# A change to a kernel

A Trainium2 kernel in Tile. Each change is traced through the code before it is run; then its result is given, and at the end why.

## The inputs

From the reference program:

~~~python
D_MODEL = 1024
BATCH = 1
SEQ = 512
DEPTH = 1
SSM_GROUP = 16
SSM_WIDTH = D_MODEL // 2
SSM_GROUPS = SSM_WIDTH // SSM_GROUP
SSM_STATE = 64
CONV_WIDTH = D_MODEL
CONV_K = 3
D_FF = 4 * D_MODEL
NORM_EPS = 1e-6
DT_MIN = 1e-3
DT_MAX = 1e-1
SPLIT_SIZES = (SSM_WIDTH, CONV_WIDTH, CONV_WIDTH, CONV_WIDTH, D_MODEL, D_MODEL)
IN_COLS = sum(SPLIT_SIZES)
SPLIT_POINTS = tuple(int(v) for v in np.cumsum(SPLIT_SIZES)[:-1])
CTX_LEN = 256
GRID_W = 64
MIX_W = D_MODEL
F_W = MIX_W // 2
F_GROUPS = 4
F_GROUP_W = F_W // F_GROUPS
DN_W = MIX_W - F_W
DN_HEADS = 4
DK = DN_W // DN_HEADS
DV = DN_W // DN_HEADS
QK_W = DN_HEADS * DK
V_W = DN_HEADS * DV
CONV_CH = 2 * QK_W + V_W
W_IN = F_W + CONV_CH + V_W + 4 * DN_HEADS
CHUNK = 64
N_GROUPS = 4
EXPERTS_PER_GROUP = 8
N_EXPERTS = N_GROUPS * EXPERTS_PER_GROUP
TOP_K = 2
D_EXPERT = D_MODEL // 2
MOE_BLOCK = 128
EPS = 1e-6
_drawn_inputs = setup_inputs
def setup_inputs(seed=0):
    out = dict(first_inputs(seed))
    for name, value in second_inputs(seed + 1).items():
        if name != "x":
            out[name + "_2"] = value
    return out
def setup_inputs(seed=0):
    import zlib
    import numpy as np
    out = dict(_drawn_inputs(seed))
    spreads = {}
    factors = {'lam_re': 64.0,
     'lam_im': 30.208,
     'log_dt': 28.752,
     'ssm_b_re': 39.779,
     'ssm_b_im': 31.544,
     'ssm_c_re': 38.712,
     'ssm_c_im': 40.552,
     'conv_b': 4.546,
     'norm_mlp_g': 2.725,
     'ctx_2': 5.347,
     'c_ctx_2': 8.0,
     'b_mod_2': 4.131,
     'norm1_g_2': 7.313,
     'onorm_g_2': 8.0,
     'norm2_g_2': 4.418,
     'b_group_2': 8.0,
     'b_router_2': 25.938,
     'final_g_2': 8.456}
    for name, (base, spread) in spreads.items():
        noise = np.random.default_rng([zlib.crc32(name.encode()), seed]).standard_normal(out[name].shape)
        drawn = base * np.exp(spread * noise) if base else spread * noise
        out[name] = __import__('jax').numpy.asarray(drawn.astype(out[name].dtype))
    for name, factor in factors.items():
        out[name] = (out[name] * factor).astype(out[name].dtype)
    return out
~~~

## The kernel

This version passes the check below. Parts that the changes do not touch are left out, as marked.

~~~python
import math
import numpy as np
from contextlib import ExitStack
import concourse.bass as bass
from concourse import mybir
F32 = mybir.dt.float32
F32R = mybir.dt.float32r
BF16 = mybir.dt.bfloat16
I32 = mybir.dt.int32
AF = mybir.ActivationFunctionType
ALU = mybir.AluOpType
PSUM = bass.MemoryType.PSUM
P = 128
D = 1024
T = 512
KD = D // P
MAGIC = 1.5 * 2.0 ** 23
FILL = 1
NW = 12
INLINE = 3
def f(t):
    return t.bitcast(F32)
def consts_np():
# ... lines 24 to 30 left out
    same = (p[:, None] // 64) == (p[None, :] // 64)
# ... lines 32 to 42 left out
    parts["ab"] = np.tile(np.concatenate([np.arange(32) * 16, np.arange(16)]), (P, 1))
    parts["iota"] = np.tile(np.arange(T), (P, 1))
# ... lines 45 to 50 left out
    def cs(num, den):
        a = 2 * np.pi * ((num % den).astype(np.float64)) / den
        return np.cos(a).astype(f32), np.sin(a).astype(f32)
# ... lines 54 to 64 left out
CONSTS, COFF = consts_np()
class Kern:
    def __init__(self, tc, es, ins):
        self.tc, self.nc, self.es, self.ins = tc, tc.nc, es, ins
        self.n = 0
        self.fillers = []
    def nm(self, s):
        self.n += 1
        return f"{s}_{self.n}"
    def pool(self, name, bufs=1, space=None, es=None, **kw):
        es = es or self.es
        if space is None:
            return es.enter_context(self.tc.tile_pool(name=name, bufs=bufs, **kw))
        return es.enter_context(self.tc.tile_pool(name=name, bufs=bufs, space=space, **kw))
    def fill(self, n=1):
        for _ in range(n):
            while self.fillers:
                try:
                    next(self.fillers[0])
                    break
                except StopIteration:
                    self.fillers.pop(0)
    def drain_fillers(self):
        while self.fillers:
            self.fill()
    def weights(self, w, r0, kt, c0, cols):
        nc = self.nc
        W = self.wp.tile([P, 8, 256], F32, tag="w", bufs=2, name=self.nm("w"))
        nc.sync.dma_start(
            W[:, :kt, :cols], w[r0:r0 + kt * P, c0:c0 + cols].rearrange("(k p) c -> p k c", p=P))
        for c in range(0, cols, P):
            H = self.wp.tile([P, 8, P], F32R, tag="wh", bufs=2, name=self.nm("wh"))
            L = self.wp.tile([P, 8, P], F32R, tag="wl", bufs=2, name=self.nm("wl"))
            nc.scalar.copy(H[:, :kt], W[:, :kt, c:c + P])
            self.lsub.tensor_sub(L[:, :kt], W[:, :kt, c:c + P], f(H[:, :kt]))
            yield H, L
    def acc3(self, ps, H, L, aH, aL, kt, sl=slice(None)):
        nc = self.nc
        for k in range(kt):
            nc.tensor.matmul(ps, H[:, k], aH[:, k, sl], start=(k == 0), stop=False)
            nc.tensor.matmul(ps, H[:, k], aL[:, k, sl], start=False, stop=False)
        for k in range(kt):
            nc.tensor.matmul(ps, L[:, k], aH[:, k, sl], start=False, stop=(k == kt - 1))
    def dense(self, w, aH, aL, consume, c0, ncols, r0=0, kt=8, fill=0):
        m = 0
        for c in range(c0, c0 + ncols, 256):
            for H, L in self.weights(w, r0, kt, c, 256):
                ps = self.pp.tile([P, T], F32, tag="acc", bufs=3, name=self.nm("acc"))
                self.acc3(ps, H, L, aH, aL, kt)
                consume(m, ps)
                m += 1
                self.fill(fill)
    def split(self, src, H, L):
        self.nc.scalar.copy(H, src)
        self.nc.vector.tensor_sub(L, src, f(H))
    def rsqrt(self, out, v, w, q, scale, eps):
        V = self.nc.vector
        V.tensor_scalar(w, v, scale, eps, op0=ALU.mult, op1=ALU.add)
        V.tensor_scalar(out.bitcast(I32), w.bitcast(I32), -0.5, 1597463007.0, op0=ALU.mult, op1=ALU.add)
        for _ in range(3):
            V.tensor_mul(q, out, out)
            V.scalar_tensor_tensor(q, q, -0.5, w, op0=ALU.mult, op1=ALU.mult)
            V.scalar_tensor_tensor(out, q, 1.5, out, op0=ALU.add, op1=ALU.mult)
    def sums(self, out, sq, nt):
        for t in range(nt):
            self.nc.tensor.matmul(out[:, t:t + 1], sq[:, t * P:(t + 1) * P], self.ones[:, 0:1], start=True, stop=True,
                                  skip_group_check=True)
    def spread(self, ps, r, nt):
        nc = self.nc
        pt = self.pp.tile([P, T], F32, tag="tp", bufs=1, name=self.nm("tp"))
        nc.tensor.transpose(pt[:nt, :P], r, self.ident)
        rt = self.cp.tile([4, P], F32, tag="rt", bufs=2, name=self.nm("rt"))
        nc.vector.tensor_copy(rt[:nt], pt[:nt, :P])
        for t in range(nt):
            nc.tensor.matmul(ps[:, t * P:(t + 1) * P], self.ident[:nt, t:t + 1].broadcast_to([nt, P]), rt[:nt],
                             start=True, stop=True, skip_group_check=True)
    def small4(self, n=4):
        return [self.cp.tile([P, n], F32, tag=f"sm{n}{i}", bufs=2, name=self.nm("sm")) for i in range(3)]
    def exp_small(self, pool, out, x, shape, tag):
        nc = self.nc
        k = pool.tile(shape, F32, tag=tag + "k", name=self.nm("ek"))
        r = pool.tile(shape, F32, tag=tag + "r", name=self.nm("er"))
        x0 = pool.tile(shape, F32, tag=tag + "x", name=self.nm("ex"))
        ki = pool.tile(shape, I32, tag=tag + "i", name=self.nm("ei"))
# ... lines 149 to 166 left out
    def setup(self):
# ... lines 168 to 175 left out
        pk = self.cp.tile([P, ins["c_pack"].shape[1]], F32, name="pk")
        nc.scalar.dma_start(pk, ins["c_pack"])
        self.c = {k: pk[:, o:o + n] for k, (o, n) in COFF.items()}
        self.ident = self.c["ident"]
        self.ones = self.cp.tile([P, P], F32, name="ones")
# ... lines 181 to 183 left out
        rows = [("b_in", 44), ("norm_mix_g", 8), ("conv_b", 8), ("conv_w", 24), ("norm_mlp_g", 8),
                ("norm_final_g", 8), ("ssm_d", 4)]
        vr = tp.tile([P, P], F32, name="vr")
        nc.vector.memset(vr, 0.0)
        self.v = {}
        vt = self.cp.tile([P, P], F32, name="vt")
# ... lines 190 to 200 left out
        lr = tp.tile([32, P], F32, name="lr")
# ... lines 202 to 205 left out
        self.lam = self.cp.tile([P, 32], F32, name="lam")
        pt = self.pp.tile([P, T], F32, tag="tp", bufs=1, name=self.nm("tp"))
# ... lines 208 to 211 left out
        self.wr = self.cp.tile([P, 8, 36], F32, name="wr")
        self.br = self.cp.tile([P, 36], F32, name="br")
# ... lines 214 to 216 left out
    def transpose(self, out, in_, eng=None):
        nc = self.nc
        pt = self.pp.tile([P, T], F32, tag="tp", bufs=1, name=self.nm("tp"))
        nc.tensor.transpose(pt[:, :P], in_, self.ident)
        (eng or nc.vector).tensor_copy(out, pt[:, :P])
    def load_rows(self, ap, tag, pool=None):
        xt = (pool or self.ap_).tile([P, 4, D], F32, tag=tag, name=self.nm("xt"))
        for t in range(4):
            (self.nc.sync, self.nc.scalar)[t % 2].dma_start(xt[:, t], ap[t * P:(t + 1) * P, :])
        return xt
    def to_cols(self, xt, take):
        for k in range(KD):
            pt = self.pp.tile([P, T], F32, tag="acc", bufs=3, name=self.nm("acc"))
            for t in range(4):
                self.nc.tensor.transpose(pt[:, t * P:(t + 1) * P], xt[:, t, k * P:(k + 1) * P], self.ident)
            take(k, pt)
    def load_x(self, ap):
        nc = self.nc
        ss, rr, rw, rq = (self.cp.tile([P, 4], F32, name="x" + n) for n in ("ss", "rr", "rw", "rq"))
        xt = self.load_rows(ap, "D")
        for t in range(4):
            sq = self.a2.tile([P, D], F32, tag="F", name=f"sq{t}")
            nc.scalar.activation(sq, xt[:, t], AF.Square, accum_out=ss[:, t:t + 1])
        self.rsqrt(rr, ss, rw, rq, 1.0 / D, 1e-6)
        xn = self.ap_.tile([P, 4, D], F32, tag="E", name="xn")
# ... lines 242 to 244 left out
        def take(k, pt):
            nc.scalar.activation(self.aH[:, k], pt, AF.Copy, scale=g[:, k:k + 1])
            nc.vector.scalar_tensor_tensor(
                self.aL[:, k], pt, g[:, k:k + 1], f(self.aH[:, k]), op0=ALU.mult, op1=ALU.subtract)
        self.to_cols(xn, take)
    def s5_prep(self, kp, sp):
        nc, ins = self.nc, self.ins
        S = [P, 16]
        def t(tag):
            return sp.tile(S, F32, tag=tag, name=self.nm(tag))
# ... lines 255 to 260 left out
        V = nc.vector
# ... lines 262 to 308 left out
        ph = sp.tile(S, F32R, name="phh")
# ... lines 310 to 313 left out
        FS = [P, 16, 48]
        fa = kp.tile(FS, F32, name="fa")
        fb = sp.tile(FS, F32, name="fb")
# ... lines 317 to 322 left out
        self.fa, self.mag = fa, kp.tile(S, F32, name="magk")
        V.tensor_copy(self.mag, mag)
        bw = sp.tile([P, 2, 16, 16], F32, name="bw")
# ... lines 326 to 328 left out
        bd = sp.tile([P, 2, 16, 32], F32, name="bd")
        nc.gpsimd.memset(bd, 0.0)
        BS = [P, 16, 16]
        m1 = sp.tile(BS, F32, name="m1")
        m2 = sp.tile(BS, F32, name="m2")
# ... lines 334 to 341 left out
        self.bbT = kp.tile([P, 2, 4, P], F32, name="bbT")
        self.ccT = kp.tile([P, 2, 4, P], F32, name="ccT")
# ... lines 344 to 347 left out
        cw = sp.tile([P, 2, 4, 64], F32, name="cw")
# ... lines 349 to 351 left out
        for i in range(2):
            for j4 in range(4):
                cd = sp.tile([P, P], F32, tag="cd", bufs=2, name=self.nm("cd"))
# ... lines 355 to 358 left out
    def s5(self, sp, u, zH, zL):
        nc = self.nc
        V, G = nc.vector, nc.gpsimd
        S = [P, T]
        def t(tag, bufs=1):
            return sp.tile(S, F32, tag=tag, bufs=bufs, name=self.nm(tag))
        st = {}
        for j in range(16):
# ... lines 367 to 379 left out
            for i in range(2):
                b = self.pp.tile(S, F32, tag="q", bufs=4, name=self.nm("bu"))
# ... lines 382 to 406 left out
            if j % 4 == 3:
                i4 = j // 4
                y = self.pp.tile(S, F32, tag="q", bufs=4, name=self.nm("y"))
# ... lines 410 to 420 left out
    def block1(self):
        nc, ins = self.nc, self.ins
        V, A = nc.vector, nc.scalar
        B = [P, KD, T]
# ... lines 425 to 428 left out
        self.aH = ap_.tile(B, F32R, tag="B", name="xH")
        self.aL = ap_.tile(B, F32R, tag="C", name="xL")
        self.halfpi = self.cp.tile([P, 1], F32, name="halfpi")
# ... lines 432 to 441 left out
        u = a2.tile([P, 4, T], F32, tag="U", name="u")
        def take_u(m, ps):
            A.activation(u[:, m], ps, AF.Identity, bias=b_in[:, m:m + 1])
        self.dense(w_in, xH, xL, take_u, 0, 512)
        zz = a2.tile([P, 2, 4, T], F32R, tag="Z", name="zz")
# ... lines 447 to 449 left out
        cH = ap_.tile(B, F32R, tag="D", name="cH")
        cL = ap_.tile(B, F32R, tag="E", name="cL")
        cw, cb = self.v["conv_w"], self.v["conv_b"]
        cv = self.pool("cv", es=es)
        vps = [cv.tile([P, T + 2], F32, name=f"vp{i}") for i in range(2)]
        for vp in vps:
            V.memset(vp[:, :2], 0.0)
        for i in range(0, 8, 2):
            st = {}
            def take_cg(m, ps):
                g = cv.tile([P, T], F32, tag="cg", bufs=3, name=self.nm("cg"))
                A.activation(g, ps, AF.Identity, bias=b_in[:, 12 + i + m:13 + i + m])
                st[m] = g
            def take_val(m, ps):
                ch = i + m
                vp = vps[m]
                V.scalar_tensor_tensor(vp[:, 2:], ps, b_in[:, 20 + ch:21 + ch], st[m], op0=ALU.add, op1=ALU.mult)
                c = cv.tile([P, T], F32, tag="cg", bufs=3, name=self.nm("cc"))
                V.tensor_scalar(c, vp[:, 2:], cw[:, 16 + ch:17 + ch], cb[:, ch:ch + 1], op0=ALU.mult, op1=ALU.add)
                V.scalar_tensor_tensor(c, vp[:, 1:T + 1], cw[:, 8 + ch:9 + ch], c, op0=ALU.mult, op1=ALU.add)
                V.scalar_tensor_tensor(c, vp[:, 0:T], cw[:, ch:ch + 1], c, op0=ALU.mult, op1=ALU.add)
                st[m] = c
            def take_bg(m, ps):
                ch = i + m
                c = st[m]
                V.scalar_tensor_tensor(c, ps, b_in[:, 4 + ch:5 + ch], c, op0=ALU.add, op1=ALU.mult)
                self.split(c, cH[:, ch], cL[:, ch])
# ... lines 477 to 479 left out
        yb = a2.tile(B, F32, tag="F", name="yb")
        def take_yb(m, ps):
            A.copy(yb[:, m], ps)
        self.dense(ins["w_conv_out"][0], cH, cL, take_yb, 0, D, fill=1)
        self.drain_fillers()
        def take_gc(m, ps):
            s = cv.tile([P, T], F32, tag="cg", bufs=3, name=self.nm("sg"))
            A.activation(s, ps, AF.Sigmoid, bias=b_in[:, 36 + m:37 + m])
            V.tensor_mul(yb[:, m], yb[:, m], s)
# ... lines 489 to 491 left out
        lp = tp = self.pool("late", es=aes)
        ya = lp.tile(B, F32, tag="G", name="ya")
        st = {}
        def take_gb(m, ps):
            s = tp.tile([P, T], F32, tag="sg", bufs=2, name=self.nm("sg"))
            A.activation(s, ps, AF.Sigmoid)
            st[m] = s
        for i in range(0, 8, 2):
            def take_ga(m, ps):
                V.tensor_mul(ya[:, i + m], ps, st[m])
            self.dense(ins["w_glu_b"][0], zH, zL, take_gb, i * P, 256, kt=4)
            self.dense(ins["w_glu_a"][0], zH, zL, take_ga, i * P, 256, kt=4)
        mH = ap_.tile(B, F32R, tag="D", name="mH")
        mL = ap_.tile(B, F32R, tag="E", name="mL")
        def take_gs(m, ps):
            s = tp.tile([P, T], F32, tag="sg", bufs=2, name=self.nm("sg"))
            A.activation(s, ps, AF.Sigmoid, bias=b_in[:, 28 + m:29 + m])
            V.tensor_mul(s, s, ya[:, m])
            V.tensor_add(s, s, yb[:, m])
            self.split(s, mH[:, m], mL[:, m])
        self.dense(w_in, xH, xL, take_gs, 3584, D)
        self.s0p = self.pool("s0p", es=self.wes, side="right")
        self.S0 = self.s0p.tile([P, 8, P], F32, name="S0")
        self.hp = hp = self.pool("hp", es=self.wes, side="right")
        self.hT = hT = hp.tile(B, F32, tag="hT", name="hT")
        self.sqa = hp.tile([P, T], F32, tag="sq", bufs=3, name="sqa")
        self.sqb = hp.tile([P, T], F32, tag="sq", bufs=3, name="sqb")
        self.to_cols(self.load_rows(ins["x"][0], "Z", a2), lambda k, pt: A.copy(hT[:, k], pt))
        gH = ap_.tile(B, F32R, tag="B", name="gH")
        gL = ap_.tile(B, F32R, tag="C", name="gL")
        sq = self.sqa
        g = self.v["norm_mlp_g"]
        def take_h(m, ps):
            V.tensor_add(hT[:, m], ps, hT[:, m])
            A.activation(gH[:, m], hT[:, m], AF.Copy, scale=g[:, m:m + 1])
            V.scalar_tensor_tensor(gL[:, m], hT[:, m], g[:, m:m + 1], f(gH[:, m]), op0=ALU.mult, op1=ALU.subtract)
            if m == 0:
                A.activation(sq, hT[:, m], AF.Square)
            else:
                s = tp.tile([P, T], F32, tag="sg", bufs=2, name=self.nm("sg"))
                A.activation(s, hT[:, m], AF.Square)
                V.tensor_add(sq, sq, s)
# ... lines 534 to 537 left out
        v2 = tp.tile([P, T], F32, name="v2")
        xp = self.pool("ctxk", es=fes)
        self.fillers.append(self.ctx_path(xp))
        gF = self.v["norm_final_g"]
        for gi in range(4):
            fH = ap_.tile(B, F32R, tag="D", name=self.nm("fH"))
            fL = ap_.tile(B, F32R, tag="E", name=self.nm("fL"))
            def take_f(m, ps):
                r = tp.tile([P, T], F32, tag="sg", bufs=2, name=self.nm("sg"))
                A.activation(r, ps, AF.Relu)
                V.tensor_mul(r, r, r)
                self.split(r, fH[:, m], fL[:, m])
            self.dense(ins["w_ff1"][0], gH, gL, take_f, gi * D, D, fill=FILL)
            if gi == 0:
                ps = self.pp.tile([P, T], F32, tag="acc", bufs=3, name=self.nm("acc"))
                nc.tensor.matmul(ps, self.ones, sq, start=True, stop=True)
                w = tp.tile([P, T], F32, tag="sg", bufs=2, name=self.nm("sg"))
                V.tensor_scalar(w, ps, 1.0 / D, 1e-6, op0=ALU.mult, op1=ALU.add)
                V.reciprocal(v2, w)
            def take_o(m, ps):
                s = tp.tile([P, T], F32, tag="sg", bufs=2, name=self.nm("sg"))
                V.tensor_mul(s, ps, v2)
                V.tensor_add(hT[:, m], hT[:, m], s)
                if gi == 3:
                    for dst, sc in ((self.sqa, 1.0), (self.sqb, gF[:, m:m + 1])):
                        if m == 0:
                            A.activation(dst, hT[:, m], AF.Square, scale=sc)
                        else:
                            s = tp.tile([P, T], F32, tag="sg", bufs=2, name=self.nm("sg"))
                            A.activation(s, hT[:, m], AF.Square, scale=sc)
                            V.tensor_add(dst, dst, s)
# ... lines 569 to 571 left out
        bes.close()
    def bview(self, a, shape):
        return a.broadcast_to(shape)
    def setup2(self, tp):
        nc, ins = self.nc, self.ins
        cp = self.cp
        vr = tp.tile([P, P], F32, name="vr2")
        vt = cp.tile([P, P], F32, name="vt2")
# ... lines 580 to 589 left out
        gw = tp.tile([P, 8, 16], F32, name="gw")
        nc.scalar.dma_start(gw, ins["w_in_2"][0][:, 2560:2576].rearrange("(k p) c -> p k c", p=P))
        self.gwH = cp.tile([P, 8, 16], F32R, name="gwH")
        self.gwL = cp.tile([P, 8, 16], F32R, name="gwL")
        self.split(gw, self.gwH, self.gwL)
        self.dtb = cp.tile([P, 8], F32, name="dtb")
        self.ea = cp.tile([P, 8], F32, name="ea")
        al = tp.tile([P, 8], F32, name="al")
# ... lines 598 to 600 left out
        self.eps = cp.tile([P, 1], F32, name="eps")
        nc.vector.memset(self.eps, 1e-6)
        self.id8 = cp.tile([8, 8], F32R, name="id8")
        nc.scalar.copy(self.id8, self.ident[:8, :8])
        self.modT = cp.tile([P, 2, 48], F32, name="modT")
    def mod(self):
        nc, ins = self.nc, self.ins
        with ExitStack() as es:
            mp = self.pool("mod", es=es)
            cv = mp.tile([16, P], F32, name="cv")
# ... lines 611 to 613 left out
            pt = self.pp.tile([P, T], F32, tag="tp", bufs=1, name=self.nm("tp"))
            nc.tensor.transpose(pt[:, :16], cv, self.ident[:16, :16])
            cT = mp.tile([P, 8, 32], F32, name="cT")
            nc.vector.memset(cT, 0.0)
            nc.vector.tensor_copy(cT[:, :, 0:2], pt[:, :16].rearrange("p (v k) -> p k v", v=2))
            bm = mp.tile([P, 3, 512], F32, name="bm")
# ... lines 620 to 625 left out
            for n in range(3):
                ps = self.pp.tile([P, T], F32, tag="q", bufs=4, name=self.nm("mod"))
                for k in range(8):
                    W = self.wp.tile([P, 8, 256], F32, tag="w", bufs=2, name=self.nm("w"))
# ... lines 630 to 637 left out
                rows = mp.tile([P, 512], F32, tag="rows", bufs=1, name=self.nm("rows"))
# ... lines 639 to 642 left out
                pt = self.pp.tile([P, T], F32, tag="tp", bufs=1, name=self.nm("tp"))
# ... lines 644 to 650 left out
    def gates(self, dp, aH, aL, nt):
        nc = self.nc
        V, A = nc.vector, nc.scalar
        S = [P, nt, 8]
        n = nt * P
        ps = self.pp.tile([P, T], F32, tag="acc", bufs=3, name=self.nm("acc"))
        self.acc3(ps[:16, :n], self.gwH, self.gwL, aH, aL, KD)
        gt = dp.tile([16, n], F32, tag="m", name=self.nm("gt"))
        A.copy(gt, ps[:16, :n])
        pt = self.pp.tile([P, T], F32, tag="tp", bufs=1, name=self.nm("tp"))
# ... lines 661 to 663 left out
        def t_(n):
            return dp.tile(S, F32, tag=n, name=self.nm(n))
# ... lines 666 to 671 left out
        A.activation(e, e, AF.Ln, bias=1.0)
        V.scalar_tensor_tensor(g, gx, 0.0, e, op0=ALU.max, op1=ALU.add)
        V.tensor_tensor(g, g, self.ea.unsqueeze(1).broadcast_to(S), op=ALU.mult)
        V.tensor_scalar(g, g, -1.0, None, op0=ALU.mult)
        return beta, g
    def delta(self, dp, nt, kT, k_tok, v_tok, beta, g, qT, Sb, fresh, E, oT):
        nc = self.nc
        V, A, M = nc.vector, nc.scalar, nc.tensor
        n = nt * P
        HT = 4 * nt
        W = HT * 64
        banks = W // 512
        hpb = 4 // banks
        def t_(tag, shape, dt=F32, bufs=1):
            return dp.tile(shape, dt, tag=tag, bufs=bufs, name=self.nm(tag))
        def q_(name):
            return self.pp.tile([P, T], F32, tag="q", bufs=4, name=self.nm(name))
# ... lines 689 to 705 left out
        pt = self.pp.tile([P, T], F32, tag="tp", bufs=1, name=self.nm("tp"))
# ... lines 707 to 713 left out
        Z = t_("Z", [P, 8, nt, 64])
# ... lines 715 to 732 left out
        A.activation(Zf, Zf, AF.Exp, scale=-1.0)
# ... lines 734 to 758 left out
        NI = 2 * HT
# ... lines 760 to 786 left out
        D = {0: x1[:, :HT], 1: x2[:, HT:NI]}
        Dt = {0: x2[:, :HT], 1: x1[:, HT:NI]}
        Pq = {0: Pq[:, :HT], 1: Pq[:, HT:NI]}
        U = t_("U", [P, 2, HT, 64])
# ... lines 791 to 823 left out
        UW = t_("m", [P, 2, HT, 64])
        for d in range(2):
            u4 = U[:, d].rearrange("p (h t) j -> p h t j", t=nt)
            def sc(a):
                return a[:, :, 4 * d:4 * d + 4].rearrange("p t h -> p h t").unsqueeze(3).broadcast_to([P, 4, nt, 64])
# ... lines 829 to 854 left out
        S = None if fresh else Sb[0]
# ... lines 856 to 863 left out
        for r in range(nch):
            fc = {0: r, 1: nch - 1 - r}
            es = esr[:, r]
            vn = self.pp.tile([P, T], F32, tag="tp", bufs=1, name=self.nm("vn"))
# ... lines 868 to 925 left out
            S = Sn
            yield
    def l2(self, sq, a, n, scale):
        nc = self.nc
        nt = n // P
        nc.scalar.activation(sq, a, AF.Square)
        ps = self.pp.tile([P, T], F32, tag="tp", bufs=1, name=self.nm("tp"))
        self.sums(ps, sq, nt)
        r, w, q = (x[:, :nt] for x in self.small4())
        self.rsqrt(r, ps[:, :nt], w, q, 1.0, 1e-6)
        pb = self.pp.tile([P, T], F32, tag="q", bufs=4, name=self.nm("bc"))
        self.spread(pb, r, nt)
        nc.vector.scalar_tensor_tensor(a, a, scale, pb[:, :n], op0=ALU.mult, op1=ALU.mult)
    def tok(self, src, dst, nt, h):
        nc = self.nc
        pt = self.pp.tile([P, T], F32, tag="tp", bufs=1, name=self.nm("tp"))
        for t in range(nt):
            nc.tensor.transpose(pt[:, t * P:(t + 1) * P], src[:, t * P:(t + 1) * P], self.ident)
        nc.scalar.copy(dst[:, :, h], pt[:, :nt * P].rearrange("p (t e) -> p t e", e=P))
    def ctx_path(self, xp):
        nc, ins = self.nc, self.ins
        V, A = nc.vector, nc.scalar
        n, nt = 256, 2
        yield from self.mod()
        kT = xp.tile([P, 4, n], F32, tag="kT", name="ckT")
        k_tok = xp.tile([P, nt, 4, P], F32, tag="kt", name="ckt")
        v_tok = xp.tile([P, nt, 4, P], F32, tag="vt", name="cvt")
        gp = xp
        ces = ExitStack()
        xp = self.pool("ctx", es=ces)
        cx = xp.tile([P, 2, D], F32, tag="cx", name="cx")
        nc.sync.dma_start(cx, ins["ctx_2"][0].rearrange("(t p) d -> p t d", p=P))
        ss, rr, rw, rq = (gp.tile([P, 2], F32, name="c" + n) for n in ("ss", "rr", "rw", "rq"))
        for t in range(2):
            sq = xp.tile([P, D], F32, tag="csq", name=self.nm("csq"))
# ... lines 961 to 964 left out
        G = gp.tile([P, 8], F32, name="gctx")
        V.tensor_scalar(G, self.modT[:, 1, 8:16], 1.0, None, op0=ALU.add)
        V.tensor_mul(G, G, self.v["norm1_g_2"])
        hH = xp.tile([P, KD, n], F32R, tag="hH", name="chH")
        hL = xp.tile([P, KD, n], F32R, tag="hL", name="chL")
        yield
        for k in range(KD):
            pt = self.pp.tile([P, T], F32, tag="tp", bufs=1, name=self.nm("tp"))
            for t in range(nt):
                nc.tensor.transpose(pt[:, t * P:(t + 1) * P], cx[:, t, k * P:(k + 1) * P], self.ident)
            y = xp.tile([P, n], F32, tag="cy", bufs=2, name=self.nm("cy"))
# ... lines 976 to 980 left out
        pads = [xp.tile([P, n + 2], F32, name=f"cpad{i}") for i in range(2)]
# ... lines 982 to 984 left out
        for h in range(8):
            if h % 2 == 0:
                wg = self.weights(ins["w_in_2"][0], 0, 8, 1024 + h * P, 256)
            H, L = next(wg)
            ps = self.pp.tile([P, T], F32, tag="acc", bufs=3, name=self.nm("acc"))
# ... lines 990 to 992 left out
            o = xp.tile([P, n], F32, tag="cy", bufs=2, name=self.nm("cy"))
            def tap(i):
                j = (3 + i) * 12 + 4 + h
                return cw[:, j:j + 1]
# ... lines 997 to 999 left out
            if h < 4:
                A.activation(kT[:, h], o, AF.Silu)
                sq = xp.tile([P, n], F32, tag="cy", bufs=2, name=self.nm("csq"))
# ... lines 1003 to 1011 left out
        with ExitStack() as des:
            dp = self.pool("cdl", es=des)
            E = dp.tile([P, 8, n], F32, name="cE")
            S1 = dp.tile([P, 8, P], F32, name="cS1")
            yield from self.delta(dp, nt, kT, k_tok, v_tok, beta, g, None, (self.S0, S1), True, E, None)
    def x_path(self):
        nc, ins = self.nc, self.ins
        V, A, M, Q = nc.vector, nc.scalar, nc.tensor, nc.gpsimd
        B = [P, KD, T]
        nt = 4
        hT, hp = self.hT, self.hp
        xp = self.pool("xp", es=self.wes, side="right")
# ... lines 1024 to 1027 left out
        x2d = self.dr.tile([P, KD, T], F32, name="x2d")
        self.lsub = Q
        def y_():
            return hp.tile([P, T], F32, tag="sq", bufs=3, name=self.nm("y"))
        def acc_():
            return self.pp.tile([P, T], F32, tag="acc", bufs=3, name=self.nm("acc"))
        G = self.cp.tile([P, 8], F32, name="gx")
# ... lines 1035 to 1041 left out
        e_ = self.cp.tile([P, 4], F32, name="e12")
# ... lines 1043 to 1049 left out
        xH = xp.tile(B, F32R, tag="B", name="hxH")
        xL = xp.tile(B, F32R, tag="C", name="hxL")
# ... lines 1052 to 1066 left out
        kT = dp.tile([P, 4, T], F32, tag="kT", name="kT")
        qT = dp.tile([P, 4, T], F32, tag="qT", name="qT")
        k_tok = dp.tile([P, nt, 4, P], F32, name="ktok")
        v_tok = dp.tile([P, nt, 4, P], F32, name="vtok")
        pad = dp.tile([P, 10, 66], F32, tag="pad", name="pad")
        Q.memset(pad, 0.0)
        def conv(tile_i, ps, out):
            pv = ps.rearrange("p (a b) -> p a b", b=64)
            o = out.rearrange("p (a b) -> p a b", b=64)
            A.copy(pad[:, 1:9, 1:65], pv)
            c = 4 * 12 + tile_i
            A.activation(o, pv, AF.Copy, scale=cw[:, c:c + 1])
            for i in range(3):
                for j in range(3):
                    if i == j == 1:
                        continue
                    c = (3 * i + j) * 12 + tile_i
                    V.scalar_tensor_tensor(o, pad[:, i:i + 8, j:j + 64], cw[:, c:c + 1], o, op0=ALU.mult, op1=ALU.add)
        def take_k(m, ps):
            y = y_()
            conv(4 + m, ps, y)
            A.activation(kT[:, m], y, AF.Silu)
            self.l2(y, kT[:, m], T, 1.0)
            self.tok(kT[:, m], k_tok, nt, m)
        def take_q(m, ps):
            y = y_()
            conv(m, ps, y)
            A.activation(qT[:, m], y, AF.Silu)
            self.l2(y, qT[:, m], T, P ** -0.5)
        def take_v(m, ps):
            y = y_()
            conv(8 + m, ps, y)
            A.activation(y, y, AF.Silu)
            self.tok(y, v_tok, nt, m)
        self.dense(w, xH, xL, take_k, 1024, 512)
        beta, g = self.gates(dp, xH, xL, nt)
        E = hp.tile([P, 8, T], F32, tag="hT", name="E")
        S1 = dp.tile([P, 8, P], F32, tag="pad", name="S1")
        late = {}
        def oT_():
            late["o"] = dp.tile([P, 4, T], F32, tag="qT", name="oT")
            return late["o"]
        gen = self.delta(dp, nt, kT, k_tok, v_tok, beta, g, qT, (self.S0, S1), False, E, oT_)
        def run(mark=None):
            for x in gen:
                if x is not None and x == mark:
                    return
# ... lines 1114 to 1118 left out
        zd = dp.tile([P, 4, T], F32, tag="z", name="sz")
        def take_z(m, ps):
            A.activation(zd[:, m], ps, AF.Silu)
        self.dense(w, xH, xL, take_z, 2048, 512)
        fT = dp.tile([P, 4, T], F32, tag="kT", name="fT")
        self.dense(w, xH, xL, lambda m, ps: A.copy(fT[:, m], ps), 0, 512)
        mxF = xp.tile([P, 2, 4, T], F32R, tag="mixF", name="mixF")
        mF, mFl = mxF[:, 0], mxF[:, 1]
        dB = xp.tile([P, 2, 2048], F32R, tag="B", name="dftB")
        dC = xp.tile([P, 4096], F32R, tag="C", name="dftC")
        c1H, c1L = dC[:, 0:256], dC[:, 256:512]
        eH, eL = dC[:, 512:1024], dC[:, 1024:1536]
        FH, FL = (dC[:, o:o + 1024].rearrange("p (a b) -> p a b", b=256) for o in (1536, 2560))
        d2H, d2L = (dB[:, i].rearrange("p (a b c d) -> p a b c d", a=2, b=2, c=2) for i in range(2))
        Wd = self.wp.tile([P, 8, 256], F32, tag="w", bufs=2, name=self.nm("w"))
        nc.sync.dma_start(Wd.rearrange("p a b -> p (a b)"), ins["c_dft2"])
        self.split(Wd.rearrange("p a b -> p (a b)"), dB[:, 0], dB[:, 1])
        Wd = self.wp.tile([P, 8, 256], F32, tag="w", bufs=2, name=self.nm("w"))
        nc.sync.dma_start(Wd[:, 0], ins["c_dft1"])
        self.split(Wd[:, 0], c1H, c1L)
        for m in range(4):
# ... lines 1140 to 1144 left out
            for b in range(2):
# ... lines 1146 to 1152 left out
                pv = p1.rearrange("p (a b) -> p a b", b=256)
                A.copy(FH[:, 2 * b:2 * b + 2], pv)
                V.tensor_sub(FL[:, 2 * b:2 * b + 2], pv, f(FH[:, 2 * b:2 * b + 2]))
            p2 = acc_()
# ... lines 1157 to 1172 left out
        h3 = xp.tile(B, F32, tag="B", name="h3")
        nc.scalar.dma_start(h3, x2d)
        def take_1(m, ps):
            V.scalar_tensor_tensor(h3[:, m], ps, mx[:, 16 + m:17 + m], h3[:, m], op0=ALU.mult, op1=ALU.add)
        self.dense(ins["w_out_2"][0], mF, mFl, take_1, 0, D, kt=4)
        oT = late["o"]
        mxO = xp.tile([P, 2, 4, T], F32R, tag="C", name="mixO")
        mO, mOl = mxO[:, 0], mxO[:, 1]
        on = self.v["onorm_g_2"]
        ps = self.pp.tile([P, T], F32, tag="tp", bufs=1, name=self.nm("tp"))
# ... lines 1183 to 1189 left out
        for h in range(4):
            pb = self.pp.tile([P, T], F32, tag="q", bufs=4, name=self.nm("bc"))
# ... lines 1192 to 1196 left out
        hs = [t[:, k] for t in (rp.tile([P, 4, T], F32, tag=f"h3{i}", name=f"h3s{i}") for i in "ab") for k in range(4)]
        sq = rp.tile([P, T], F32, name="sqo")
        def take_2(m, ps):
            V.scalar_tensor_tensor(hs[m], ps, mx[:, 16 + m:17 + m], h3[:, m], op0=ALU.mult, op1=ALU.add)
            if m == 0:
                A.activation(sq, hs[m], AF.Square)
            else:
                s = y_()
                A.activation(s, hs[m], AF.Square)
                V.tensor_add(sq, sq, s)
        self.dense(ins["w_out_2"][0], mO, mOl, take_2, 0, D, r0=512, kt=4)
        self.acc = rp.tile([P, 4, D], F32, name="x3")
        for t in range(4):
            for hf in range(2):
                ps = self.pp.tile([P, T], F32, tag="q", bufs=4, name=self.nm("x3"))
                for k in range(4):
                    M.transpose(ps[:, k * P:(k + 1) * P], hs[4 * hf + k][:, t * P:(t + 1) * P], self.ident)
                A.copy(self.acc[:, t, 512 * hf:512 * hf + 512], ps)
        ps = acc_()
        self.sums(ps, sq, nt)
# ... lines 1217 to 1220 left out
        G2 = self.cp.tile([P, 8], F32, name="gm")
        V.tensor_scalar(G2, mx[:, 32:40], 1.0, None, op0=ALU.add)
        V.tensor_mul(G2, G2, self.v["norm2_g_2"])
        xm = rp.tile(B, F32, tag="xm", name="xmT")
        for k in range(KD):
            V.tensor_mul(xm[:, k], hs[k], pb)
            A.activation(xm[:, k], xm[:, k], AF.Identity, scale=G2[:, k:k + 1], bias=mx[:, 24 + k:25 + k])
        self.wes.close()
        self.route(xm)
    def route(self, xm):
        nc, ins = self.nc, self.ins
        V, A, M = nc.vector, nc.scalar, nc.tensor
        rp = self.rp
        self.rank = rp.tile([P, 4, 32], F32, name="rank")
        self.vals = vals = rp.tile([P, 4, 16, 4], F32R, name="vals")
        self.toks = rp.tile([P, 4, 2], F32R, name="toks")
        self.extra = rp.tile([1, 33], I32, name="extra")
        self.xmd = self.dr.tile([T + 1, D], F32, name="xmd")
        es = ExitStack()
        self.ew = self.pool("ew", reuse_waits="tile")
        xp = self.pool("rtmp", es=es, side="right")
        one, tri = xp.tile([P, P], BF16, name="oneb"), xp.tile([P, P], BF16, name="trib")
        V.tensor_copy(one, self.ones)
        V.tensor_copy(tri, self.c["triS"])
        lt_ps = self.pp.tile([P, T], F32, tag="q", bufs=4, name="lt")
        for k in range(KD):
            M.matmul(lt_ps[:36], self.wr[:, k], xm[:, k], start=(k == 0), stop=(k == KD - 1))
        lt = xp.tile([36, T], F32, name="lts")
        A.copy(lt, lt_ps[:36])
        lg_ps = self.pp.tile([P, T], F32, tag="tp", bufs=1, name="lg")
        for t in range(4):
            M.transpose(lg_ps[:, 36 * t:36 * t + 36], lt[:, t * P:(t + 1) * P], self.ident[:36, :36])
        for t in range(4):
            row = xp.tile([P, D], F32, tag="row", bufs=4, name=self.nm("row"))
            for hf in range(2):
                ps = self.pp.tile([P, T], F32, tag="acc", bufs=3, name=self.nm("acc"))
                for k in range(4):
                    M.transpose(ps[:, k * P:(k + 1) * P], xm[:, 4 * hf + k, t * P:(t + 1) * P], self.ident)
                cs = slice(512 * hf, 512 * hf + 512)
                A.copy(row[:, cs], ps)
            nc.scalar.dma_start(self.xmd[t * P:(t + 1) * P, :], row)
        zr = xp.tile([1, D], F32, name="zr")
# ... lines 1263 to 1265 left out
        def t_(*shape, dt=F32):
            cnt[0] += 1
            return xp.tile([P, *shape], dt, name=f"rt{cnt[0]}")
        L = t_(4, 36)
        V.tensor_tensor(L, lg_ps[:, :144].rearrange("p (t c) -> p t c", c=36),
                        self.br.unsqueeze(1).broadcast_to([P, 4, 36]), op=ALU.add)
        X = mybir.AxisListType.X
        iota = self.c["iota"]
        def bc(a, n):
            return a.unsqueeze(2).broadcast_to([P, 4, n])
        def first_max(a, n):
            m, q, pm, oh = t_(4), t_(4, n), t_(4), t_(4, n)
            V.tensor_reduce(m, a, axis=X, op=ALU.max)
            V.tensor_tensor(q, a, bc(m, n), op=ALU.is_equal)
            V.scalar_tensor_tensor(q, q, -100.0, iota[:, :n].unsqueeze(1).broadcast_to([P, 4, n]),
                                   op0=ALU.mult, op1=ALU.add)
            V.tensor_reduce(pm, q, axis=X, op=ALU.min)
            V.tensor_tensor(oh, q, bc(pm, n), op=ALU.is_equal)
            return m, oh
        def softmax(a, m, n):
            e, s = t_(4, n), t_(4)
            V.tensor_tensor(e, a, bc(m, n), op=ALU.subtract)
            A.activation(e, e, AF.Exp)
            V.tensor_reduce(s, e, axis=X, op=ALU.add)
            V.reciprocal(s, s)
            V.tensor_tensor(e, e, bc(s, n), op=ALU.mult)
            return e
        def pick(e, oh, n):
            q, s = t_(4, n), t_(4)
            V.tensor_mul(q, e, oh)
            V.tensor_reduce(s, q, axis=X, op=ALU.add)
            return s
# ... lines 1298 to 1309 left out
        _, o2 = first_max(e2, 8)
        oh12, mk = t_(4, 8), t_(4, 32, dt=BF16)
        def spread(a, b):
            V.tensor_tensor(a.rearrange("p t (g e) -> p t g e", g=4), ogB, b.unsqueeze(2).broadcast_to(S4), op=ALU.mult)
# ... lines 1314 to 1316 left out
        rk = self.pp.tile([P, T], F32, tag="q", bufs=4, name="rk")
        M.matmul(rk[:, :128], tri, mk, start=True, stop=False, skip_group_check=True)
        for n in (3, 2, 1):
            M.matmul(rk[:, 32 * (4 - n):128], one, mk[:, :n], start=False, stop=(n == 1), skip_group_check=True)
        for t in range(4):
            M.matmul(rk[0:1, 128:160], one[:, 0:1], mk[:, t], start=(t == 0), stop=(t == 3), skip_group_check=True)
        V.scalar_tensor_tensor(self.rank, rk[:, :128].rearrange("p (t e) -> p t e", e=32), 1.0, mk,
                               op0=ALU.add, op1=ALU.mult)
# ... lines 1325 to 1354 left out
    def moe(self, out):
        nc, ins, tc = self.nc, self.ins, self.tc
        V, A, M = nc.vector, nc.scalar, nc.tensor
        X = mybir.AxisListType.X
        mp = self.pool("moe", reuse_waits="tile")
        wp = self.ew
        pp = self.pool("mps", space=PSUM)
# ... lines 1362 to 1364 left out
        r1 = self.rp.tile([P, 2, D], F32, tag="h3a", name="moe1")
        yr = self.rp.tile([P, 2, D], F32R, tag="h3b", name="moey")
        r2 = self.rp.tile([P, 4, D], F32, tag="xm", name="moe2")
        m5, fg, yH, yL = r1[:, 0], r1[:, 1], yr[:, 0], yr[:, 1]
        def t_(tag, shape, dt=F32, bufs=1):
            return mp.tile(shape, dt, tag=tag, bufs=bufs, name=self.nm(tag))
        def p_(tag, bufs):
            return pp.tile([P, 512], F32, tag=tag, bufs=bufs, name=self.nm(tag))
        def expert(i):
            return i % 4 * 8 + i // 4
        def load(i):
            e = expert(i)
            ts = []
            for w, k0, n in ((wu, 0, 4), (wg, 0, 4), (wu, 4, 4), (wg, 4, 4), (wd, 0, 2), (wd, 2, 2)):
                tl = wp.tile([P, 2048], F32, tag="ew", bufs=NW, name=self.nm("ew"))
                nc.sync.dma_start(tl.rearrange("p (k c) -> p k c", k=n),
                                  w[e, k0 * P:(k0 + n) * P].rearrange("(k p) c -> p k c", p=P))
                ts.append(tl.rearrange("p (k c) -> p k c", k=n))
            return ts
        def onehot(p):
            oh = t_("oh", [P, 4, P], F32R, bufs=2)
            V.tensor_tensor(oh.rearrange("p t (e s) -> p t e s", e=2), iota[:, :64].unsqueeze(1).unsqueeze(1).broadcast_to([P, 4, 2, 64]),
                            self.rank[:, :, expert(2 * p):expert(2 * p) + 9:8].unsqueeze(3).broadcast_to([P, 4, 2, 64]),
                            op=ALU.is_equal)
            return oh
        def per_slot(oh, v):
            pw = p_("cb", 3)
            for t in range(4):
                M.matmul(pw[:, :v.shape[-1]], oh[:, t], v[:, t], start=(t == 0), stop=(t == 3))
            return pw
        def indices(oh, tag):
            pw = per_slot(oh, self.toks)
            idxf, idx = t_("idf" + tag, [P, 1], bufs=4), t_("idx" + tag, [P, 1], I32, bufs=4)
            V.tensor_scalar(idx, pw[:, 0:1], float(T), None, op0=ALU.add)
            V.tensor_scalar(idxf, pw[:, 0:1], float(T), None, op0=ALU.add)
            return idxf, idx
        def weights(p, oh):
            pw = per_slot(oh, self.vals[:, :, p])
            wsl = t_("wsl", [P, 1], bufs=4)
            for i in range(2):
                hs = slice(64 * i, 64 * i + 64)
                V.tensor_reduce(wsl[hs], pw[hs, 2 * i:2 * i + 2], axis=X, op=ALU.add)
            return wsl
        def fetch(p, oh):
            idxf, idx = indices(oh, "")
            xt = r2[:, p % 2]
            gather(xt, idx)
            return xt, idxf
        def columns(p):
            xt = lists[p][0]
            xs = r2[:, 2 + p % 2].rearrange("p (k s) -> p k s", k=8)
            for hf in range(2):
                ps = p_("xt", 2)
                for k in range(4):
                    kk = 4 * hf + k
                    M.transpose(ps[:, k * P:(k + 1) * P], xt[:, kk * P:(kk + 1) * P], self.ident)
                A.copy(xs[:, 4 * hf:4 * hf + 4], ps.rearrange("p (k s) -> p k s", k=4))
            return xs
        def gate_up(ws, xs, s0, x=""):
            gu = p_("gu", 1)
            for k in range(8):
                for j in range(2):
                    M.matmul(gu[64 * j:64 * j + 64], xs[:, k, s0:s0 + 64], ws[2 * (k // 4) + j][:, k % 4],
                             start=(k == 0), stop=(k == 7), tile_position=(0, 64 * j), skip_group_check=True)
            sg = t_("sg" + x, [64, 512])
            A.activation(sg, gu[64:], AF.Silu)
            hid = t_("hid" + x, [64, 512])
            V.tensor_mul(hid, gu[:64], sg)
            return hid
        def hidden(hid, x=""):
            pt = p_("tr", 1)
            for q in range(4):
                M.transpose(pt[:, q * 64:(q + 1) * 64], hid[:, q * P:(q + 1) * P], self.ident[:64, :64])
            hT = t_("hT" + x, [P, 4, 64], bufs=1 if x else 2)
            V.tensor_copy(hT, pt[:, :256].rearrange("p (k s) -> p k s", k=4))
            return hT
        def down(ws, hT, wsl, yH, yL, i):
            rows = slice(64 * i, 64 * i + 64)
            dn = p_("dn", 1)
            for q in range(4):
                for j in range(2):
                    M.matmul(dn[64 * j:64 * j + 64], hT[:, q], ws[4 + q // 2][:, q % 2, 512 * j:512 * j + 512],
                             start=(q == 0), stop=(q == 3), tile_position=(0, 64 * j), skip_group_check=True)
            for j in range(2):
                cs = slice(512 * j, 512 * j + 512)
                y = t_("y", [P, 512], bufs=2)[rows]
                V.scalar_tensor_tensor(y, dn[64 * j:64 * j + 64], wsl, m5[rows, cs], op0=ALU.mult, op1=ALU.mult)
                A.copy(yH[rows, cs], y)
                V.tensor_sub(yL[rows, cs], y, f(yH[rows, cs]))
        def combine(oT, y, ns, ts):
            yH, yL = y
            for j in range(2):
                cs = slice(512 * j, 512 * j + 512)
                for t in ts:
                    ps = p_("cb", 3)
                    M.matmul(ps, oT[:ns, t * P:(t + 1) * P], yH[:ns, cs], start=True, stop=False)
                    M.matmul(ps, oT[:ns, t * P:(t + 1) * P], yL[:ns, cs], start=False, stop=True)
                    V.tensor_add(acc[:, t, cs], acc[:, t, cs], ps)
        def places(rank, o, tag=""):
            oh = t_("oh1" + tag, [P, 4, P], F32R)
            if o:
                rk = t_("rk1" + tag, [P, 4, 1])
                V.tensor_scalar(rk, rank, -float(o), None, op0=ALU.add)
                rank = rk
            V.tensor_tensor(oh.rearrange("p t (r s) -> p t r s", r=4), iota[:, :32].unsqueeze(1).unsqueeze(1).broadcast_to([P, 4, 4, 32]),
                            rank.unsqueeze(2).broadcast_to([P, 4, 4, 32]), op=ALU.is_equal)
            return oh
        def spots(i, oh, tag=""):
            idxf, idx = indices(oh, "1" + tag)
            pw = per_slot(oh, self.vals[:, :, i // 2])
            w1 = t_("w1" + tag, [P, 1], bufs=4)
            c = 2 * (i % 2)
            V.tensor_reduce(w1, pw[:, c:c + 2], axis=X, op=ALU.add)
            return w1, idxf, idx
        def gather(xt, idx):
            nc.gpsimd.indirect_dma_start(
                out=xt, out_offset=None, in_=self.xmd,
                in_offset=bass.IndirectOffsetOnAxis(ap=idx, axis=0))
        def block(ws, w1, idxf, xt, r):
            ps = p_("xt", 2)
            for k in range(8):
                M.transpose(ps[:, 32 * k:32 * k + 32], xt[r:r + 32, k * P:k * P + P], self.ident[r:r + 32, r:r + 32])
            xs = t_("xs1", [P, 8, 32])
            V.tensor_copy(xs, ps[:, :256].rearrange("p (k s) -> p k s", k=8))
            oT = t_("oT1", [64, T], F32R)
            V.tensor_scalar(oT, iota[:64], idxf[:64], None, op0=ALU.is_equal)
            gu = p_("cb", 3)
            for k in range(8):
                for o in range(4):
                    j, c = divmod(o, 2)
                    M.matmul(gu[32 * o:32 * o + 32, :256], xs[:, k], ws[2 * (k // 4) + j][:, k % 4, 256 * c:256 * c + 256],
                             start=(k == 0), stop=(k == 7), tile_position=(0, 32 * o), skip_group_check=True)
            sg, hid = t_("sg1", [64, 256]), t_("hid1", [64, 256])
            A.activation(sg, gu[64:, :256], AF.Silu)
            V.tensor_mul(hid, gu[:64, :256], sg)
            pt = p_("xt", 2)
            for h in range(2):
                M.transpose(pt[:, h * 64:h * 64 + 64], hid[:, h * P:h * P + P], self.ident[:64, :64])
            hT = t_("hT1", [P, 4, 32])
            V.tensor_copy(hT.rearrange("p (c h) s -> p h c s", h=2), pt[:, :P].rearrange("p (h c s) -> p h c s", h=2, c=2))
# ... lines 1505 to 1533 left out
        def lower(e, ws, hT, y):
            down(ws, hT, wsl[e // 2][64 * (e % 2):64 * (e % 2) + 64], *y, e % 2)
        def more(p):
            xt = t_("xt1", [64, D], bufs=2)
            res = []
            for i in (2 * p, 2 * p + 1):
                e, r = expert(i), 32 * (i % 2)
                w1, idxf, idx = spots(i, places(self.rank[:, :, e:e + 1], 64))
                nx = nc.values_load(self.extra[0:1, e:e + 1], engines=[mybir.EngineType.Pool], min_val=0, max_val=14)
                with tc.If(nx > 0):
                    gather(xt[r:r + 32], idx[:32])
                res.append((w1, idxf, xt, r))
            return res
        def length(i):
            e = expert(i)
            return nc.values_load(self.extra[0:1, e:e + 1], engines=engs, min_val=0, max_val=14)
        def longer(i, ws, nx, w1, idxf, xt, r):
            e = expert(i)
            with ExitStack() as ies:
                ies.enter_context(tc.If(nx > 0))
                block(ws, w1, idxf, xt, r)
                for b in range(1, INLINE):
                    ies.enter_context(tc.If(nx > b))
                    further(i, ws, places(self.rank[:, :, e:e + 1], 64 + 32 * b, "i"), xt, r)
        def further(i, ws, oh, xt, r):
            w1, idxf, idx = spots(i, oh, "i")
            gather(xt[r:r + 32], idx[:32])
            block(ws, w1, idxf, xt, r)
# ... lines 1562 to 1595 left out
        V.tensor_scalar(oT, iota, lists[15][1], None, op0=ALU.is_equal)
# ... lines 1597 to 1612 left out
        ss, rr, rw, rq = (mp.tile([P, 4], F32, name="f" + n) for n in ("ss", "rr", "rw", "rq"))
# ... lines 1614 to 1621 left out
    def run(self, out):
        self.ppes = ExitStack()
        self.es.enter_context(self.ppes)
        self.dr = self.pool("dram", space=bass.MemoryType.DRAM)
        self.mod5 = self.dr.tile([1, D], F32, name="mod5")
        self.setup()
        self.block1()
        self.x_path()
        self.ppes.close()
        self.moe(out)
_INS = ["x", "norm_mix_g", "w_in", "b_in", "lam_re", "lam_im", "log_dt", "ssm_b_re", "ssm_b_im", "ssm_c_re",
# ... lines 1633 to 1636 left out
_OUT = (1, T, D)
def build(tc, ins, out):
    with ExitStack() as es:
        Kern(tc, es, ins).run(out)
def kernel(**inputs):
# ... lines 1642 to 1648 left out
    for name, a in data.items():
        arrays[f"in_{name}_dram"] = a
        ins[name] = nc.dram_tensor(f"in_{name}_dram", a.shape, mybir.dt.from_np(a.dtype), kind="ExternalInput").ap()
    out = nc.dram_tensor("out_0_dram", _OUT, F32, kind="ExternalOutput").ap()
# ... lines 1653 to 1657 left out
~~~

## The check

Each version is built for the chip and then run in the instruction-level simulator with its race detector on. The run must end, and the outputs must be finite and agree with the reference within bounds. A version can fail by a data race, a semaphore race, a deadlock, NaN or inf, wrong values, a read of memory that it has not written, or a refusal by the build. The simulator fills memory that was never written with NaN and refuses most reads of bytes that still belong to an earlier tile. Tile gives a tile its slot at its first write; tiles of one tag take their slots in the order in which the code first writes them, while other ready work may be reordered; a deadlock over slots is found when the kernel is built. The race detector takes semaphore waits and drains, with what follows from them, as order. Queue order serves between TensorE's matmuls and transposes, except in the row-tile case below; on another engine it does not order a compute instruction's write after an earlier compute instruction's read, whatever the distance. It also counts as data races, when nothing orders them, two engines on one PSUM bank and 32-partition quadrant, reads included; two matmuls from different row tiles of one tiling mode into one bank and quadrant; and two Pool instructions in which different Q7 cores both read or both write the same 16 partitions, the cores being counted from each operand's start partition. A wait on an engine's compute instruction covers its earlier compute instructions. Most reads of SBUF or PSUM bytes last written under another tensor's name are refused, padding included.

## Change 1, to the kernel above

~~~diff
--- before.py
+++ after.py
@@ -1238,15 +1238,19 @@
         self.xmd = self.dr.tile([T + 1, D], F32, name="xmd")
         es = ExitStack()
         self.ew = self.pool("ew", reuse_waits="tile")
+        self.lp = self.pool("lists")
         xp = self.pool("rtmp", es=es, side="right")
         one, tri = xp.tile([P, P], BF16, name="oneb"), xp.tile([P, P], BF16, name="trib")
         V.tensor_copy(one, self.ones)
         V.tensor_copy(tri, self.c["triS"])
         lt_ps = self.pp.tile([P, T], F32, tag="q", bufs=4, name="lt")
         for k in range(KD):
-            M.matmul(lt_ps[:36], self.wr[:, k], xm[:, k], start=(k == 0), stop=(k == KD - 1))
+            for h in range(2):
+                M.matmul(lt_ps[64 * h:64 * h + 36, :256], self.wr[:, k], xm[:, k, 256 * h:256 * h + 256], start=(k == 0),
+                         stop=(k == KD - 1), tile_position=(0, 64 * h), skip_group_check=True)
         lt = xp.tile([36, T], F32, name="lts")
-        A.copy(lt, lt_ps[:36])
+        for h in range(2):
+            A.copy(lt[:, 256 * h:256 * h + 256], lt_ps[64 * h:64 * h + 36, :256])
         lg_ps = self.pp.tile([P, T], F32, tag="tp", bufs=1, name="lg")
         for t in range(4):
             M.transpose(lg_ps[:, 36 * t:36 * t + 36], lt[:, t * P:(t + 1) * P], self.ident[:36, :36])
@@ -1366,8 +1370,8 @@
         yr = self.rp.tile([P, 2, D], F32R, tag="h3b", name="moey")
         r2 = self.rp.tile([P, 4, D], F32, tag="xm", name="moe2")
         m5, fg, yH, yL = r1[:, 0], r1[:, 1], yr[:, 0], yr[:, 1]
-        def t_(tag, shape, dt=F32, bufs=1):
-            return mp.tile(shape, dt, tag=tag, bufs=bufs, name=self.nm(tag))
+        def t_(tag, shape, dt=F32, bufs=1, pool=mp):
+            return pool.tile(shape, dt, tag=tag, bufs=bufs, name=self.nm(tag))
         def p_(tag, bufs):
             return pp.tile([P, 512], F32, tag=tag, bufs=bufs, name=self.nm(tag))
         def expert(i):
@@ -1382,7 +1386,7 @@
                 ts.append(tl.rearrange("p (k c) -> p k c", k=n))
             return ts
         def onehot(p):
-            oh = t_("oh", [P, 4, P], F32R, bufs=2)
+            oh = t_("oh", [P, 4, P], F32R, 2, self.lp)
             V.tensor_tensor(oh.rearrange("p t (e s) -> p t e s", e=2), iota[:, :64].unsqueeze(1).unsqueeze(1).broadcast_to([P, 4, 2, 64]),
                             self.rank[:, :, expert(2 * p):expert(2 * p) + 9:8].unsqueeze(3).broadcast_to([P, 4, 2, 64]),
                             op=ALU.is_equal)
@@ -1394,7 +1398,7 @@
             return pw
         def indices(oh, tag):
             pw = per_slot(oh, self.toks)
-            idxf, idx = t_("idf" + tag, [P, 1], bufs=4), t_("idx" + tag, [P, 1], I32, bufs=4)
+            idxf, idx = t_("idf" + tag, [P, 1], F32, 4, self.lp), t_("idx" + tag, [P, 1], I32, 4, self.lp)
             V.tensor_scalar(idx, pw[:, 0:1], float(T), None, op0=ALU.add)
             V.tensor_scalar(idxf, pw[:, 0:1], float(T), None, op0=ALU.add)
             return idxf, idx
~~~

### Trace

1. The diff, hunk by hunk.
- Hunk 1a: `route` opens an SBUF pool `self.lp = self.pool("lists")` between `ew` and `rtmp`.
- Hunk 1b: the router matmul into `lt_ps` (PSUM tag "q", bufs=4) becomes two accumulation groups, h=0 and h=1, interleaved per k. They write partitions 0:36 and 64:100, columns 0:256, at `tile_position=(0, 64 * h)`.
- Hunk 1c: one `A.copy` into `lt` [36, 512] becomes two.
- Hunk 2: `t_` in `moe` gains `pool=mp`.
- Hunk 3: tag "oh" ([P,4,P] F32R, bufs 2) moves from `mp` to `self.lp`.
- Hunk 4: tags "idf"+tag and "idx"+tag ([P,1], bufs 4) move to `self.lp`.

2. Shapes of the new matmuls. `self.wr[:, k]` is [128, 36], so K=128 and M=36. The moving operand `xm[:, k, 256 * h:256 * h + 256]` is [128, 256].
- k=0, h=0: out `lt_ps[0:36, :256]`, tokens 0..255, start.
- k=0, h=1: out `lt_ps[64:100, :256]`, tokens 256..511, start.
- k=4: the same two outputs, neither start nor stop.
- k=7: both stop.
Each output is 256 × 4 = 1024 bytes a partition, inside one 2 KiB bank. The Trainium skill, "TensorE: Matmul & The Clock Gate", states that the tile position must match the operands' start partitions: the row from the SBUF operands, the column from the PSUM output. The rows start at partition 0 and the outputs at 0 and 64, giving (0,0) and (0,64). Both fp32 operands are in SBUF and the output is fp32 in PSUM, all legal.

3. Does the start of h=1 clear the written-bits of h=0? The Trainium skill, "PSUM — Partial Sum Buffer", states that a first matmul clears the bits of the whole bank on ⌈M/32⌉·32 partitions from the output's first partition, and that groups in different quadrants of a bank are independent. With M=36, ⌈36/32⌉·32 = 64.
- h=0 clears partitions 0..63, quadrants 0 and 1.
- h=1 clears partitions 64..127, quadrants 2 and 3.
The ranges are disjoint. At k=1, h=0 finds its bits on columns 0..255 still set and adds; h=1 does likewise. Each group sums eight k terms. No third group writes `lt_ps`, and `skip_group_check=True` is given for the interleaving.

4. Is there a bank conflict between the two groups? Both matmuls use all 128 rows at row position 0, so they are the same row tile in different column tiles, and their quadrants differ. The condition of different row tiles in one bank and quadrant is not met. Neighbours on TensorE: before come the `sums` and spread matmuls of `x_path`; after come the transposes into `lg_ps` (tag "tp") and "acc" tiles, which are other live tiles and so other banks. The reuse of the "q" slot is covered by Tile's release of the previous tile in that slot.

5. The copies.
- h=0: `lt[:, 0:256]` from `lt_ps[0:36, :256]`.
- h=1: `lt[:, 256:512]` from `lt_ps[64:100, :256]`.
Both read only what step 2 wrote. Columns 256..511 of `lt_ps` and partitions 36..63 and 100..127 are never read. Together the copies fill all 36 × 512 elements of `lt`, with token t·128+i in column t·128+i as before, so the four transposes `lt[:, t * P:(t + 1) * P]` get the same data: t=0,1 from h=0 and t=2,3 from h=1.

6. Is the h=1 copy legal, reading from partition 64 and writing from partition 0 on ScalarE? Each operand carries its own start address with one count of 36 channels. The span 64..99 starts on a quadrant boundary and lies in the upper half of the partitions; the output 0..35 lies in the lower half. The shift by 64 from PSUM is the form of `A.activation(sg, gu[64:], AF.Silu)` with `sg` [64, 512] at partition 0, here with 36 channels instead of 64. The Trainium skill does not say whether a 36-partition span from 64 is restricted, so a small build risk stays.

7. Can the h=0 copy read the bank while the last h=1 matmul (k=7) still writes it? The copy reads quadrants 0 and 1 and that matmul writes quadrants 2 and 3, so even an overlap is not the same bank and quadrant. Tile also serializes two engines on one bank of one tensor, so the copy follows that matmul. The two copies are both on ScalarE, write disjoint columns of `lt`, and only read PSUM.

8. Pool order. `self.wes.close()` runs before `self.route(xm)`. `self.lp` is entered on `self.es`, default side, after `ew`. `rtmp` is on the right side under its own `es`, and `moe` opens `mp` later on `self.es`. The default side stacks `ew`, `lists`, `moe` and unwinds in reverse when `self.es` closes, so `lists` outlives every use in `moe`. The close of `rtmp` is in the lines left out of `route`.

9. Space. "oh": 4 × 128 × 4 = 2048 bytes × 2 = 4096 bytes a partition. The index tags come from `indices(oh, "")`, `spots(i, …)` with "1", and `spots(i, oh, "i")` with "1i": six tags of four small padded slots. During `moe` these bytes move from `mp` to `lists`, leaving the total the same. During `route` the total grows by a little over 4 KiB, beside `ew` at 12 × 8192 = 98304 bytes, the `rp` tiles and `rtmp` (four rows of 4096 bytes, plus other tiles). The full total cannot be formed from the printed lines.

10. Positional arguments. `t_("oh", [P, 4, P], F32R, 2, self.lp)` maps to dt=F32R, bufs=2, pool=`self.lp`. The idf call gives F32 and 4, the idx call I32 and 4, matching the old values. The default `pool=mp` binds at definition, and `mp` is assigned above it. All other callers keep `mp`.

11. Who writes the moved tiles before their first read? `oh` is written whole by `V.tensor_tensor(oh.rearrange("p t (e s) -> p t e s", e=2), …)`, 4 × 2 × 64 elements, before `per_slot` reads `oh[:, t]`. `idx` and `idxf` are written on all 128 partitions by the two `V.tensor_scalar` lines before `gather` and the `is_equal` lines read them. Each is written and read under its own tile name.

12. Does dropping `reuse_waits="tile"` matter? `mp` has it and `lists` does not. Slot reuse within a tag stays with Tile, whose release of a tile depends on all its accessors. For "oh", p=2 takes the slot freed by p=0 after its `per_slot` matmuls. For "idx", the fifth tile waits on the first one's gather. Slot counts and write order are unchanged, so no new slot cycle arises. The less certain case is the tags "1" and "1i": `idx` is read inside `tc.If(nx > 0)` and `further` allocates inside nested `If` blocks, now in a pool with default waits. The driving loop is left out, and no printed line shows a missing order.

13. Weighing. Numerics, written-bits, coverage of `lt` and bank use all close on printed lines. The riskiest new access is the second `start=(k == 0)` matmul into the bank of `lt_ps`; it is closed by the slice `lt_ps[64 * h:64 * h + 36, :256]`, which keeps the groups in quadrants 0–1 and 2–3. What remains is possible only: a build refusal over space during `route`, and the reuse waits of `lists` around the conditional blocks. The forecast is a pass.

Verdict before the run: it passes the check (chance of passing: 80 in 100).

### Result

The version passed the check.

## Why change 1 passed

A near version failed with a data race:

~~~text
PsumBankConflict: PSUM bank conflict (core 0): PE WRITE(lg_9884) and the earlier PE WRITE(lg_9884) both use PSUM bank 0, partitions 0-31, and nothing orders them: the earlier instruction is PE instruction #5544 and engine PE is only synchronized with PE instructions through #5536. PSUM collision: two Tensor Engine matmuls from different row tiles (stationary operands at SBUF partitions 0 and 64, tiling mode 64x128) write the same PSUM bank quadrant (partitions 0-127 and 0-127) without ordering. The PE array runs different row tiles of one tiling mode concurrently; on trn2 this is NRT error 1004 (PSUM_COLLISION) at 4 or more fp32 columns per matmul and silently wrong sums at 1-2 columns.
[cut]
~~~

From that version to this one:

~~~diff
--- before.py
+++ after.py
@@ -1249,11 +1249,10 @@
                 M.matmul(lt_ps[64 * h:64 * h + 36, :256], self.wr[:, k], xm[:, k, 256 * h:256 * h + 256], start=(k == 0),
                          stop=(k == KD - 1), tile_position=(0, 64 * h), skip_group_check=True)
-        lt = xp.tile([P, 256], F32, name="lts")
+        lt = xp.tile([36, T], F32, name="lts")
         for h in range(2):
-            A.copy(lt[64 * h:64 * h + 36], lt_ps[64 * h:64 * h + 36, :256])
+            A.copy(lt[:, 256 * h:256 * h + 256], lt_ps[64 * h:64 * h + 36, :256])
         lg_ps = self.pp.tile([P, T], F32, tag="tp", bufs=1, name="lg")
         for t in range(4):
-            rows = slice(64 * (t // 2), 64 * (t // 2) + 36)
-            M.transpose(lg_ps[:, 36 * t:36 * t + 36], lt[rows, t % 2 * P:t % 2 * P + P], self.ident[rows, rows])
+            M.transpose(lg_ps[:, 36 * t:36 * t + 36], lt[:, t * P:(t + 1) * P], self.ident[:36, :36])
         for t in range(4):
             row = xp.tile([P, D], F32, tag="row", bufs=4, name=self.nm("row"))
~~~

The change splits the router logits into two groups on partitions 0:36 and 64:100 of `lt_ps`. The easiest place to break is how those halves are carried into the four transposes that share the bank of `lg_ps`. The line `A.copy(lt[:, 256 * h:256 * h + 256], lt_ps[64 * h:64 * h + 36, :256])` into `lt` [36, T] brings both halves to partition 0. All four transposes then read `lt[:, t * P:(t + 1) * P]` with `self.ident[:36, :36]`: one row tile, for which queue order counts.

The near version kept h=1 at partition 64 and used `rows = slice(64 * (t // 2), 64 * (t // 2) + 36)`. Then t=0,1 ran from partition 0 and t=2,3 from partition 64, all writing partitions 0-127 of `lg_ps`. The message names two PE writes of `lg_9884` in bank 0, operands at partitions 0 and 64, tiling mode 64x128; the pair is likely t=2 against t=0 or t=1.

The rule stands in the message and in the Trainium skill, "PSUM — Partial Sum Buffer": different row tiles of one tiling mode must not write one bank and quadrant unsynchronized, even at disjoint columns; the two agree. Each write is 36 columns wide, above the 4 at which error 1004 is raised. Neither version is shown run on a chip.

The trace in hindsight. Step 5 held the deciding fact, both copies landing in `lt` [36, 512] at partition 0, but used it for coverage only. Step 4 tested row tiles for the `lt_ps` matmuls alone; the transposes into `lg_ps` were never tested, and step 13 named a different risk. The pass settles, for build and simulator, the 36-partition read from 64 (step 6), space during `route` (step 9), and the reuse waits of `lists` on these inputs (step 12). Steps 8 and 12 rested on left-out lines; step 6 leaned on the passing `gu[64:]` line; step 12 left the effect of `reuse_waits="tile"` open.

To carry over. When a result is split over partitions 0 and 64, check the start partition of the SBUF operands of every later matmul or transpose that reads it. Those from different row tiles of one tiling mode must not write the same PSUM bank and quadrant on queue order alone, even at disjoint columns.
